# A change to a kernel

A Trainium2 kernel in raw Bass. Each change is traced through the code before it is run; then its result is given, and at the end why.

## The inputs

From the reference program:

~~~python
D_MODEL = 1024
BATCH = 1
SEQ = 256
DEPTH = 2
N_EVEN = (DEPTH + 1) // 2
N_ODD = DEPTH // 2
D_PLE = 256
D_FF = 2816
EPS = 1e-6
N_NORMS = 5
NEG_BIG = -1e30
F_MIN = 1e-6
LB_MAX = 0.999
A_HEADS = 8
A_HEAD_DIM = 64
A_WIDTH = A_HEADS * A_HEAD_DIM
A_CHUNK = 128
B_HEADS = 4
B_KEY_DIM = 128
B_VAL_DIM = 128
B_KW = B_HEADS * B_KEY_DIM
B_VW = B_HEADS * B_VAL_DIM
B_CHUNK = 64
EVEN_IN = 2 * A_WIDTH + 2 * B_KW + 2 * B_VW
EVEN_OUT = A_WIDTH + B_VW
C_HEADS = 8
C_NOPE = 128
C_ROPE = 64
C_V = 128
C_QK = C_NOPE + C_ROPE
Q_LORA = 384
KV_LORA = 256
ODD_IN = Q_LORA + KV_LORA + C_ROPE
ATTN_BLOCK = 128
ROPE_THETA = 10000.0
ATTN_SCALE = C_QK ** -0.5
DEPTH_2 = 1
ATTN_HEADS = 6
ATTN_HEAD_DIM = 64
ATTN_WIDTH = ATTN_HEADS * ATTN_HEAD_DIM
MOBA_BLOCK = 256
MOBA_TOPK = 3
MOBA_QUERY_CHUNK = 64
SSD_HEADS = 6
SSD_HEAD_DIM = 64
SSD_WIDTH = SSD_HEADS * SSD_HEAD_DIM
SSD_GROUPS = 2
SSD_STATE = 128
SSD_CONV = 4
SSD_CHUNK = 128
XBC_WIDTH = SSD_WIDTH + 2 * SSD_GROUPS * SSD_STATE
def setup_inputs(seed=0):
    out = dict(first_inputs(seed))
    for name, value in second_inputs(seed + 1).items():
        if name != "x":
            out[name + "_2"] = value
    return out
def setup_inputs(seed=0):
    import zlib
    import numpy as np
    out = dict(_drawn_inputs(seed))
    spreads = {}
    factors = {'gmlp_v_norm': 8.0,
     'gmlp_b_s': 8.0,
     'hgrn_out_norm': 8.0,
     'mla_q_a_norm': 8.0,
     'mla_kv_a_norm': 8.0,
     'mla_q_norm': 8.0,
     'mla_k_norm': 8.0,
     'conv_b_2': 7.12,
     'd_skip_2': 23.657,
     'ssd_norm_2': 15.111,
     'norm_ffn_2': 2.918,
     'norm_mix_2': 3.086,
     'dt_bias_2': 2.812,
     'a_log_2': 3.428,
     'pool_scale_2': 8.0}
    for name, (base, spread) in spreads.items():
        noise = np.random.default_rng([zlib.crc32(name.encode()), seed]).standard_normal(out[name].shape)
        drawn = base * np.exp(spread * noise) if base else spread * noise
        out[name] = __import__('jax').numpy.asarray(drawn.astype(out[name].dtype))
    for name, factor in factors.items():
        out[name] = (out[name] * factor).astype(out[name].dtype)
    return out
~~~

## The kernel

This version passes the check below. Parts that the changes do not touch are left out, as marked.

~~~python
import math
from contextlib import ExitStack
import concourse.bass as bass
from concourse import mybir
class Steps:
    def __init__(self, sem, names, calls=1):
        self.sem, self.names, self.calls, self.said = sem, names, calls, 0
    def after(self, name, call=0):
        return call * len(self.names) + self.names.index(name) + 1
    def done(self, instruction, name, call=0):
        self.said += 1
        assert self.said == self.after(name, call), (name, self.names[(self.said - 1) % len(self.names)])
        instruction.then_inc(self.sem, 1)
def build_block(nc, io, out):
    f32, f32r, i32 = mybir.dt.float32, mybir.dt.float32r, mybir.dt.int32
    ALU, ACT, AX = mybir.AluOpType, mybir.ActivationFunctionType, mybir.AxisListType
    P = 128
    T, D = io["x"].shape[1:]
    TT = T // P
    KT = D // P
    FF = io["ffn_w_gate"].shape[3]
    HC = 256
    NCH = FF // HC
    EPS = 1e-6
    assert T == 256 and D == 1024 and FF % HC == 0
    SLOT = 2048
    RING = 3
# ... lines 28 to 37 left out
    for name in PLAN:
        call_base.append([])
        bank_base.append([])
        for c, n in enumerate(FEATURES_OF[name]):
# ... lines 42 to 46 left out
    ROWS_A = 115
    CONVW, CONVB, ROWS_B = 0, 28, 35
    with ExitStack() as stack:
        def sb(name, shape, dt=f32):
            return stack.enter_context(nc.sbuf_tensor(name, shape, dt))
        def sem(name):
            return stack.enter_context(nc.semaphore(name))
        SPARE = 10240
        raw = sb("raw", [P, RING, SLOT])
        wh = sb("wh", [P, RING, SLOT], f32r)
        wl = sb("wl", [P, RING, SLOT], f32r)
        x = sb("x_rows", [P, TT, D])
        xn = sb("xn", [P, TT, D])
        hth = sb("hth", [P, KT, T], f32r)
        htl = sb("htl", [P, KT, T], f32r)
        silu_g = sb("silu_g", [P, TT, HC])
        prod = sb("prod", [P, TT, HC])
        prod_h = sb("prod_h", [P, 2, T], f32r)
        prod_l = sb("prod_l", [P, 2, T], f32r)
        r_diag = silu_g[:, 0, :].rearrange("p (t n) -> p t n", t=TT)
        ident = sb("ident", [P, P])
        rows_a = sb("rows_a", [P, P])
        rows_b = sb("rows_b", [P, P])
        cols = sb("cols", [P, ROWS_A])
        conv_cols = sb("conv_cols", [P, ROWS_B])
        r_row = sb("r_row", [P, T])
        ones = sb("ones", [P, P])
        mean_sq = sb("mean_sq", [P, TT])
        rstd = sb("rstd", [P, TT])
        minus_half = sb("minus_half", [P, 16])
        p_high = sb("p_high", [P, 2, T], f32r)
        p_low = sb("p_low", [P, 2, T], f32r)
# ... lines 79 to 82 left out
        vnorm = sb("vnorm", [P, 512])
        onorm = sb("onorm", [P, 128])
        qk_norm = sb("qk_norm", [P, 2, 64])
        ssd_gain = sb("ssd_gain", [P, 384])
        pool_gain = sb("pool_gain", [P, 256])
        dt_bias = sb("dt_bias", [P, 6])
        a_log = sb("a_log", [P, 6])
        d_skip = sb("d_skip", [P, 6])
        inv_freq = sb("inv_freq", [P, 32])
        pos_i = sb("pos_i", [P, TT], i32)
        lb = sb("lb", [P, 3, 4])
        with ExitStack() as lower:
            lower.enter_context(nc.sbuf_tensor("below_spare", [P, SPARE], f32))
            spare_h = lower.enter_context(nc.sbuf_tensor("spare_h", [P, 2, SLOT], f32r))
            spare_l = lower.enter_context(nc.sbuf_tensor("spare_l", [P, 2, SLOT], f32r))
        arena = sb("arena", [P, 20552])
        ps = stack.enter_context(nc.psum_tensor("ps", [P, 8, 512], f32))
        def bank(b, w=512):
            return ps[:, b, 0:w]
        raw_loaded = [sem(f"raw_loaded{r}") for r in range(RING)]
        first_loaded = [sem(f"first_loaded{j}") for j in range(2)]
        first_high = sem("first_high")
        first_low = sem("first_low")
        high_ready = sem("high_ready")
        split_ready = sem("split_ready")
        weights_used = sem("weights_used")
        x_loaded = sem("x_loaded")
        params_loaded = sem("params_loaded")
        gains_rows_loaded = sem("gains_rows_loaded")
        rows_loaded = sem("rows_loaded")
        ident_ready = sem("ident_ready")
        consts_ready = sem("consts_ready")
        cols_turned = sem("cols_turned")
        cols_ready = sem("cols_ready")
        x_ready = sem("x_ready")
# ... lines 118 to 148 left out
        def load_slot(sp, n, pieces):
            if n >= RING:
                sp.wait_ge(split_ready, n - RING + 1)
            assert len(pieces) == 2
            for dst, src in pieces:
                sp.dma_start(dst, src).then_inc(raw_loaded[n % RING], 16)
        def raw_view(n, k, w):
            return raw[:, n % RING, 0:k * w].rearrange("p (k n) -> p k n", k=k)
        width = [SLOT] * total
        for s, name in enumerate(PLAN):
# ... lines 159 to 165 left out
                    width[base[s] + 4 + j] = 4 * 262
        spare = {base[s] + u: u for s in range(1, len(PLAN)) if PLAN[s - 1] == "ple" for u in range(2)}
        def high_of(n):
            return spare_h[:, spare[n], :] if n in spare else wh[:, n % RING, :]
        def low_of(n):
# ... lines 171 to 195 stand in the diff
              .then_inc(split_ready, 1)
        class Ahead:
            def __init__(self, split):
                self.split, self.n = split, 0
            def through(self, eng, n):
                while self.n <= min(n, total - 1):
                    self.split(eng, self.n)
                    self.n += 1
            def before(self, eng, n):
                self.through(eng, n + RING - 1)
        act_ahead, dve_ahead = Ahead(split_high), Ahead(split_low)
        def take_slot(pe, n):
            pe.wait_ge(split_ready, n + 1)
# ... lines 209 to 217 left out
        def high_by(pe, s, c, banks_n):
            pe.wait_ge(cols_high, bank_base[s][c] + banks_n)
        def by_rows(outs, k, n, kk, w, first, last, off=0, cols_n=None):
            c = cols_n or w
            a, b = wh[:, n % RING, kk * w + off:kk * w + off + c], wl[:, n % RING, kk * w + off:kk * w + off + c]
            for tt in range(TT):
                m = product(outs[tt], hth[:, k, tt * P:(tt + 1) * P], htl[:, k, tt * P:(tt + 1) * P], a, b, first, last)
            return m
        def by_columns(o, k, n, kk, w, off, first, last):
            c = kk * w + off
            a, b = high_of(n)[:, c:c + P], low_of(n)[:, c:c + P]
            nc.tensor.matmul(o, b, hth[:, k, :], start=first, stop=False)
            nc.tensor.matmul(o, a, hth[:, k, :], start=False, stop=False)
            return nc.tensor.matmul(o, a, htl[:, k, :], start=False, stop=last)
        def project_out(pe, s, c, n, by_halves=True, rest=None, order=(0, 1, 2, 3)):
            for j in range(4):
                take_slot(pe, n + j)
                turned_by(pe, s, c, j + 1)
# ... lines 236 to 238 left out
                for i, (kk, half, tt) in enumerate(pieces):
                    k, at = 2 * order[j] + kk, kk * D + half * 512
                    m = product(bank(4 + 2 * tt + half), hth[:, k, tt * P:(tt + 1) * P], htl[:, k, tt * P:(tt + 1) * P],
                                wh[:, (n + j) % RING, at:at + 512], wl[:, (n + j) % RING, at:at + 512], j + kk == 0, j + kk == 4)
# ... lines 243 to 247 left out
        def load_square(sp, n, w, order=(0, 1, 2, 3)):
            v = w.rearrange("(k p) n -> p k n", p=P)
            for s, b in enumerate(order):
# ... lines 251 to 257 left out
        def rows_product(pe, n, outs, first_of=None, halfway=None, after_k=None):
            for half in range(2):
                take_slot(pe, n + half)
                for kk in range(4):
                    if first_of is not None and kk % 2 == 0:
                        turned_by(pe, first_of, 0, 2 * half + kk // 2 + 1)
# ... lines 264 to 270 left out
        def columns_product(pe, n, outs, w, first_of=None, halfway=None):
            for half in range(2):
                take_slot(pe, n + half)
                for kk in range(4):
                    if first_of is not None and kk % 2 == 0:
                        turned_by(pe, first_of, 0, 2 * half + kk // 2 + 1)
                    for j, o in enumerate(outs):
# ... lines 278 to 281 left out
        def turn_bank(b, n_k, src, to):
            for k in range(2 * b, min(2 * b + 2, n_k)):
                for tt in range(TT):
                    at = (k % 2) * T + tt * P
                    m = nc.tensor.transpose(ps[:, to, at:at + P], src[:, tt, k * P:(k + 1) * P], ident[:, :])
# ... lines 287 to 293 stand in the diff
        def turn_act(act, s, c, n_k, gain=None, banks=(0, 1, 2, 3), dst=None, part=None, order=(0, 1, 2, 3)):
            dst = hth if dst is None else dst
            for i in range(*(part or (0, (n_k + 1) // 2))):
                b = order[i]
                act.wait_ge(turned, bank_base[s][c] + i + 1)
                for k in range(2 * b, min(2 * b + 2, n_k)):
                    o = (k % 2) * T
                    g = 1.0 if gain is None else cols[:, gain + k:gain + k + 1]
                    m = nc.scalar.activation(dst[:, k, :], ps[:, banks[b], o:o + T], ACT.Copy, scale=g)
                m.then_inc(cols_high, 1)
        def turn_dve(dve, s, c, n_k, gain=None, banks=(0, 1, 2, 3), dst=None, dst_h=None, part=None, order=(0, 1, 2, 3)):
            dst = htl if dst is None else dst
            dst_h = hth if dst_h is None else dst_h
            for i in range(*(part or (0, (n_k + 1) // 2))):
                b = order[i]
                dve.wait_ge(cols_high, bank_base[s][c] + i + 1)
                for k in range(2 * b, min(2 * b + 2, n_k)):
                    o = (k % 2) * T
                    g = 1.0 if gain is None else cols[:, gain + k:gain + k + 1]
                    m = nc.vector.scalar_tensor_tensor(out=dst[:, k, :], in0=ps[:, banks[b], o:o + T], scalar=g,
                                                       in1=dst_h[:, k, :].bitcast(f32), op0=ALU.mult, op1=ALU.subtract)
                m.then_inc(cols_low, 1)
# ... lines 316 to 321 left out
        def turn_tile(pe, s, tt, u):
            pe.wait_ge(x_ready, 4 * (s - 1) + 2 * tt + u + 1)
            for k in range(4 * u, 4 * u + 4):
                m = nc.tensor.transpose(tile_turned(tt, u, k), x[:, tt, k * P:(k + 1) * P], ident[:, :])
            m.then_inc(turned, 1)
        def tile_act(act, s, tt, u, gain):
            act.wait_ge(turned, bank_base[s][0] + 2 * tt + u + 1)
            for k in range(4 * u, 4 * u + 4):
                m = nc.scalar.activation(hth[:, k, tt * P:(tt + 1) * P], tile_turned(tt, u, k), ACT.Copy,
                                         scale=cols[:, gain + k:gain + k + 1])
# ... lines 332 to 334 left out
        def tile_dve(dve, s, tt, u, gain):
            for k in range(4 * u, 4 * u + 4):
# ... lines 337 to 340 left out
                m = nc.vector.scalar_tensor_tensor(out=htl[:, k, tt * P:(tt + 1) * P], in0=tile_turned(tt, u, k),
                                                   scalar=cols[:, gain + k:gain + k + 1], in1=hth[:, k, tt * P:(tt + 1) * P].bitcast(f32),
                                                   op0=ALU.mult, op1=ALU.subtract)
# ... lines 344 to 346 left out
        def tile_by(pe, s, tt, k):
            if k == 0:
                pe.wait_ge(pair_low, TT * ples[s - 1] + tt + 1)
            if k in (2, 4):
                turned_by(pe, s, 0, 2 * tt + k // 4 + 1)
        def tile_high_by(pe, s, tt, k):
            if k == 0:
                pe.wait_ge(pair_high, TT * ples[s - 1] + tt + 1)
            else:
                high_by(pe, s, 0, 2 * tt + k // 4 + 1)
        def turned_by(pe, s, c, banks_n):
            pe.wait_ge(cols_low, bank_base[s][c] + banks_n)
        def half_tile(pe, s, tt, u):
            pe.wait_ge(x_ready, 4 * (s - 1) + 2 * tt + u + 1)
            for k in range(4 * u, 4 * u + 4):
                m = nc.tensor.transpose(ps[:, 2 * tt + u, (k % 4) * P:(k % 4 + 1) * P], x[:, tt, k * P:(k + 1) * P], ident[:, :])
            m.then_inc(turned, 1)
        def half_tile_act(act, s, tt, u, gain):
            act.wait_ge(turned, bank_base[s][0] + 2 * tt + u + 1)
            for k in range(4 * u, 4 * u + 4):
                m = nc.scalar.activation(hth[:, k, tt * P:(tt + 1) * P], ps[:, 2 * tt + u, (k % 4) * P:(k % 4 + 1) * P], ACT.Copy,
                                         scale=cols[:, gain + k:gain + k + 1])
# ... lines 369 to 371 left out
        def half_tile_dve(dve, s, tt, u, gain):
# ... lines 373 to 376 left out
            for k in range(4 * u, 4 * u + 4):
                m = nc.vector.scalar_tensor_tensor(out=htl[:, k, tt * P:(tt + 1) * P], in0=ps[:, 2 * tt + u, (k % 4) * P:(k % 4 + 1) * P],
                                                   scalar=cols[:, gain + k:gain + k + 1], in1=hth[:, k, tt * P:(tt + 1) * P].bitcast(f32),
                                                   op0=ALU.mult, op1=ALU.subtract)
            m.then_inc(cols_low, 1)
# ... lines 382 to 391 stand in the diff
                act_ahead.through(act, base[s] + 1)
            elif gain is not None:
                turn_act(act, s, 0, KT, gain, banks, part=(0, 2))
# ... lines 395 to 401 stand in the diff
                nc.scalar.activation(xn[:, tt, :], x[:, tt, :], ACT.Square, scale=1 / math.sqrt(D),
                                     accum_out=mean_sq[:, tt:tt + 1]).then_inc(sq_ready, 1)
        def norm_tiles_act(act, s, gain):
            for u in range(2):
                tile_act(act, s, 1, u, gain)
# ... lines 407 to 415 left out
            return 0 < s < len(PLAN) and PLAN[s] == "ffn" and PLAN[s - 1] != "ple"
        def turn_ahead(pe, s):
            if turned_ahead(s):
                for b in range(2):
                    turn_x(pe, s, b, FFN_BANKS[b])
# ... lines 421 to 430 stand in the diff
                dve_ahead.through(dve, base[s] + 1)
                for u in range(2):
                    half_tile_dve(dve, s, 1, u, gain)
            else:
                if not turned_ahead(s):
                    turn_dve(dve, s, 0, KT, gain, banks, part=(0, 2))
                dve_ahead.through(dve, base[s] + 1)
                turn_dve(dve, s, 0, KT, gain, banks, part=(2, 4))
        def rms(eng, s):
            eng.wait_ge(rstd_ready, TT * (s + 1))
        def rms_diagonals(dve, s, r):
            rms(dve, s)
            for tt in range(TT):
                m = nc.vector.tensor_scalar(r_diag[:, tt, :], ident[:, :], rstd[:, tt:tt + 1], None, ALU.mult)
# ... lines 445 to 454 left out
        def add_result(dve, s, scale):
            following = base[s] + SLOTS_OF[PLAN[s]]
            dve_ahead.through(dve, following)
            for half in range(2):
                if half == 0:
                    dve.wait_ge(half_ready, len([p for p in PLAN[:s] if p != "ple"]) + 1)
                else:
                    dve.wait_ge(weights_used, base[s] + SLOTS_OF[PLAN[s]])
                for tt in range(TT):
                    a = x[:, tt, half * 512:(half + 1) * 512]
                    nc.vector.scalar_tensor_tensor(out=a, in0=bank(4 + 2 * tt + half), scalar=scale, in1=a,
# ... lines 466 to 471 stand in the diff
            d = w_down.rearrange("(k p) n -> p k n", p=P)
            def gate_up(slot, half, c0):
                v = raw_view(slot, 4, 2 * HC)
                return [(v[:, :, 0:HC], g[:, 4 * half:4 * half + 4, bass.ds(c0, HC)]),
                        (v[:, :, HC:2 * HC], u[:, 4 * half:4 * half + 4, bass.ds(c0, HC)])]
            def down(slot, k0):
                v = raw_view(slot, 2, D)
                return [(v[:, j:j + 1, :], d[:, bass.ds(k0 + j, 1), :]) for j in range(2)]
            for j in range(2):
                if n == 0:
# ... lines 482 to 487 stand in the diff
                sp.wait_ge(raw_loaded[0], 32)
            with sp.Fori(0, NCH - 1) as i:
                for j in range(3):
                    sp.wait_ge(split_ready, i * 3 + (n + 2 + j - RING + 1))
                    pieces = gate_up(n + 2 + j, j, i * HC + HC) if j < 2 else down(n + 4, i * 2)
                    for dst, src in pieces:
                        sp.dma_start(dst, src).then_inc(raw_loaded[(n + 2 + j) % RING], 16)
# ... lines 495 to 497 left out
        def ffn_pe(pe, n, s, f):
            def gate_up(place, k, b=0):
                m = by_rows([bank(b), bank(b + 1)], k, place, k % 4, 2 * HC, k == 0, k == KT - 1)
                if k % 4 == 3:
                    m.then_inc(weights_used, 1)
            def down(place, first, last, halfway=None):
# ... lines 504 to 507 left out
                for i, (kk, tt, half) in enumerate(pieces):
                    at = kk * D + half * 512
                    m = product(bank(4 + 2 * tt + half), h[:, tt, kk * P:(kk + 1) * P], l[:, tt, kk * P:(kk + 1) * P],
                                wh[:, place % RING, at:at + 512], wl[:, place % RING, at:at + 512],
# ... lines 512 to 519 left out
            def turn_product(b=2):
                for tt in range(TT):
                    for kk in range(2):
                        at = tt * HC + kk * P
                        m = nc.tensor.transpose(ps[:, b, at:at + P], prod[:, tt, kk * P:(kk + 1) * P], ident[:, :])
                m.then_inc(prod_turned, 1)
            def turn_other_rows():
                pe.wait_ge(rows_loaded, 16 * ROWS_DMAS)
                nc.tensor.transpose(ps[:, 5, 0:ROWS_A], rows_a[0:ROWS_A, :], ident[0:ROWS_A, 0:ROWS_A])
                nc.tensor.transpose(ps[:, 5, P:P + ROWS_B], rows_b[0:ROWS_B, :], ident[0:ROWS_B, 0:ROWS_B]).then_inc(cols_turned, 1)
            def first_by_features(pe):
                if not turned_ahead(s):
# ... lines 532 to 557 stand in the diff
                    elif b in (0, 2) or s == 0:
                        take_slot(pe, n + b // 2)
# ... lines 560 to 568 stand in the diff
                    for u in range(2):
                        take_slot(pe, n + u)
                        w = [slice(kk * 2 * HC, (kk + 1) * 2 * HC) for kk in range(4)]
                        for group in (((0, 1), (2, 3)) if u == 0 else ((4, 5, 6, 7),)):
                            tile_high_by(pe, s, tt, group[0])
                            for k in group:
                                product_high(bank(tt), hth[:, k, t], high_of(n + u)[:, w[k % 4]], low_of(n + u)[:, w[k % 4]], k == 0)
                            tile_by(pe, s, tt, group[0])
                            for k in group:
                                m = product_low(bank(tt), htl[:, k, t], high_of(n + u)[:, w[k % 4]], k == KT - 1)
# ... lines 579 to 583 left out
            def chunk(c, first):
                for half in range(2):
                    pe.wait_ge(split_ready, c * 3 + (n + half))
# ... lines 587 to 589 left out
                pe.wait_ge(split_ready, c * 3 + (n + 2))
# ... lines 591 to 596 left out
            for half in range(2):
                take_slot(pe, n + 2 + half)
# ... lines 599 to 604 left out
            take_slot(pe, n + 4)
# ... lines 606 to 618 left out
            for half in range(2):
                take_slot(pe, n + 3 * c - 1 + half)
# ... lines 621 to 623 left out
            take_slot(pe, n + 3 * c + 1)
            down(n + 3 * c + 1, False, False, turn_last)
            pe.wait_ge(prod_low, (f + 1) * NCH)
            take_slot(pe, n + FFN_SLOTS - 1)
            down(n + FFN_SLOTS - 1, False, True)
        def ffn_act(act, n, s, f):
            def silu(used, b=0):
                act.wait_ge(weights_used, used)
                for tt in range(TT):
                    nc.scalar.activation(silu_g[:, tt, :], ps[:, b + tt, 0:HC], ACT.Silu, scale=rstd[:, tt:tt + 1]).then_inc(silu_ready, 1)
# ... lines 634 to 640 left out
            def high(c):
                act.wait_ge(blocks_moved, c * 16 + f * (NCH - 2) * 16)
                nc.scalar.activation(prod_tiles(prod_h), moved_tiles, ACT.Copy).then_inc(prod_high, 1)
            def high_turned(i, b, to):
                act.wait_ge(prod_turned, 2 * f + i)
                nc.scalar.activation(to[:, :, :], bank(b).rearrange("p (t k) -> p t k", t=TT), ACT.Copy)\
                  .then_inc(prod_high, 1)
            def split(c, j):
                r = (n + j) % RING
                act.wait_ge(raw_loaded[r], c * 32 + 32 * ((n + j) // RING + 1))
                act.wait_ge(weights_used, c * 3 + (n + j - RING + 1))
                nc.scalar.activation(wh[:, r, :], raw[:, r, :], ACT.Copy).then_inc(high_ready, 1)
# ... lines 653 to 659 left out
            if s == 0:
                act.wait_ge(cols_turned, 2)
                nc.scalar.activation(cols[:, MIX2:ROWS_A], ps[:, 5, MIX2:ROWS_A], ACT.Copy).then_inc(cols_ready, 1)
                nc.scalar.activation(conv_cols[:, :], ps[:, 5, P:P + ROWS_B], ACT.Copy).then_inc(cols_ready, 1)
# ... lines 664 to 689 left out
            if s + 1 in ple_of:
                turn_act(act, s + 1, 0, 2, dst=p_high, banks=(3,))
            act_ahead.before(act, n + FFN_SLOTS - 1)
        def ffn_dve(dve, n, s, f):
            def multiply(c, b=0):
                for tt in range(TT):
                    dve.wait_ge(silu_ready, c * TT + (f * NCH * TT + tt + 1))
                    m = nc.vector.scalar_tensor_tensor(out=prod[:, tt, :], in0=ps[:, b + tt, HC:2 * HC], scalar=rstd[:, tt:tt + 1],
# ... lines 698 to 703 left out
            def low(c):
                dve.wait_ge(prod_high, c + (f * NCH + 1))
                nc.vector.tensor_tensor(prod_tiles(prod_l), moved_tiles, prod_tiles(prod_h).bitcast(f32),
                                        ALU.subtract).then_inc(prod_low, 1)
            def low_turned(c, b, to, high):
                dve.wait_ge(prod_high, c + (f * NCH + 1))
                nc.vector.tensor_tensor(to[:, :, :], bank(b).rearrange("p (t k) -> p t k", t=TT),
                                        high[:, :, :].bitcast(f32), ALU.subtract).then_inc(prod_low, 1)
            def split(c, j):
                r = (n + j) % RING
                dve.wait_ge(high_ready, c * 3 + (n + j + 1))
                nc.vector.tensor_tensor(wl[:, r, :], raw[:, r, :], wh[:, r, :].bitcast(f32), ALU.subtract)\
                  .then_inc(split_ready, 1)
# ... lines 717 to 722 left out
            if s == 0:
                dve.wait_ge(cols_ready, 3)
                nc.vector.tensor_tensor(lb[:, 0, :], cols[:, LB:LB + 4], cols[:, LB:LB + 4], ALU.subtract).then_inc(lb_steps, 1)
            multiply(0)
            if s == 0:
# ... lines 728 to 730 left out
                dve_link(dve, nc.vector.tensor_tensor(lb[:, 0, :], lb[:, 2, :], lb[:, 2, :], ALU.subtract))
# ... lines 732 to 753 left out
            if s + 1 in ple_of:
                turn_dve(dve, s + 1, 0, 2, dst=p_low, dst_h=p_high, banks=(3,))
# ... lines 756 to 760 left out
        last_h, last_l = hth[:, KT - 2:KT, :], htl[:, KT - 2:KT, :]
# ... lines 762 to 768 left out
        final_sq = arena[:, 1024:1024 + TT * D].rearrange("p (t n) -> p t n", t=TT)
        last_sq = arena[:, 4096:4097]
# ... lines 771 to 777 left out
        p_rows = arena[:, 0:TT * HC].rearrange("p (t n) -> p t n", t=TT)
        ple_sq = arena[:, 1024:1024 + TT * D].rearrange("p (t n) -> p t n", t=TT)
        gained = arena[:, 5120:5120 + TT * D].rearrange("p (t n) -> p t n", t=TT)
        ple_ms = arena[:, 4096:4096 + 2 * TT]
        ple_warm = arena[:, 4104:4105]
        ple_rs = arena[:, 4100:4100 + TT]
        gain_row = arena[:, 8192:8192 + D]
# ... lines 785 to 795 left out
        def ple_pe(pe, s, l):
# ... lines 797 to 799 left out
            turned_by(pe, s, 0, 1)
            take_slot(pe, n)
            for tt in range(TT):
                for kk in range(2):
                    for half in range(2):
                        c = kk * D + half * 512
                        m = product(bank(2 * tt + half), p_high[:, kk, tt * P:(tt + 1) * P], p_low[:, kk, tt * P:(tt + 1) * P],
                                    wh[:, n % RING, c:c + 512], wl[:, n % RING, c:c + 512], kk == 0, kk == 1)
# ... lines 808 to 811 left out
            turned_by(pe, s, 1, 4)
            def gate_piece(j, kk, half, tt):
                k, at, r = 2 * j + kk, kk * D + half * 512, (n + 1 + j) % RING
                return product(bank(4 + 2 * tt + half), hth[:, k, tt * P:(tt + 1) * P], htl[:, k, tt * P:(tt + 1) * P],
                               wh[:, r, at:at + 512], wl[:, r, at:at + 512], k == 0, k == KT - 1)
            for j in range(2):
                take_slot(pe, n + 1 + j)
# ... lines 819 to 823 left out
            for tt in range(TT):
                for j in (2, 3):
                    take_slot(pe, n + 1 + j)
# ... lines 827 to 829 left out
                    for i, (kk, half) in enumerate(pieces):
# ... lines 831 to 839 left out
            else:
# ... lines 841 to 843 left out
                for _ in range(30):
                    nc.tensor.transpose(ps[:, 4, 0:P], ident[:, :], ident[:, :])
        def ple_act(act, s, l):
            n = base[s]
            turn_act(act, s, 1, KT, GAINS + (5 * l + 3) * KT, PLE_BANKS)
# ... lines 849 to 854 left out
            def part(tt, half):
                return xn[:, tt, half * 512:(half + 1) * 512]
            def sigmoid(tt, half):
# ... lines 858 to 861 left out
                ple_gate.done(nc.scalar.activation(part(tt, half), bank(4 + 2 * tt + half), ACT.Sigmoid, scale=rstd[:, tt:tt + 1]),
                              f"sigmoid{tt}{half}", l)
            def squares(tt, half):
                act.wait_ge(ple_vector.sem, ple_vector.after(f"product{tt}{half}", l))
                at = 2 * tt + half
                ple_gate.done(nc.scalar.activation(ple_sq[:, tt, half * 512:(half + 1) * 512], part(tt, half), ACT.Square,
# ... lines 868 to 896 left out
        def ple_dve(dve, s, l):
            n = base[s]
            turn_dve(dve, s, 1, KT, GAINS + (5 * l + 3) * KT, PLE_BANKS, part=(0, 2))
            dve_ahead.through(dve, n + 1)
            turn_dve(dve, s, 1, KT, GAINS + (5 * l + 3) * KT, PLE_BANKS, part=(2, 4))
# ... lines 902 to 906 left out
            def gain(tt):
                for half in range(2):
                    o = slice(half * 512, (half + 1) * 512)
                    dve.wait_ge(ple_vector.sem, ple_vector.after(f"product{tt}{half}", l))
                    ple_vector.done(nc.vector.tensor_tensor(gained[:, tt, o], xn[:, tt, o], gain_row[:, o], ALU.mult), f"gained{tt}{half}", l)
            def add(tt):
                dve.wait_ge(ple_rstd.sem, ple_rstd.after(f"rstd{tt}", l))
                dve.wait_ge(ple_vector.sem, ple_vector.after(f"gained{tt}1", l))
                for half in range(2):
                    o = slice(half * 512, (half + 1) * 512)
# ... lines 917 to 921 left out
            gain(0)
# ... lines 923 to 927 left out
            gain(1)
# ... lines 929 to 931 left out
        class Arena:
            def __init__(self):
                self.at = 0
            def __call__(self, n, pattern=None, **sizes):
                v = arena[:, self.at:self.at + n]
                self.at += n
                assert self.at <= arena.shape[1], self.at
                return v.rearrange(pattern, **sizes) if pattern else v
        def repeated(v, axis, n):
            v = v.unsqueeze(axis)
            return v.broadcast_to([n if i == axis else d for i, d in enumerate(v.shape)])
# ... lines 943 to 959 left out
        e_z = [ar(H * T, "p (h t) -> p h t", h=H) for _ in LEVELS]
# ... lines 961 to 1712 left out
        def mla_dve(dve, s):
# ... lines 1714 to 1729 left out
            rest, part = 2 * math.pi, 6.28125
            for _ in range(3):
                dve_link(dve, nc.vector.scalar_tensor_tensor(out=m_ang, in0=m_n, scalar=-part, in1=m_ang, op0=ALU.mult, op1=ALU.add))
                rest -= part
                part = math.ldexp(round(math.ldexp(rest, 20)), -20) if _ == 0 else rest
# ... lines 1735 to 1921 left out
        def hybrid_pe(pe, s):
# ... lines 1923 to 2033 left out
            def out_piece(k, half, tts=range(TT)):
                at, r = (k % 2) * D + half * 512, OUT_PLACE[k] % RING
                for tt in tts:
                    c = column.get(k, k)
                    m = product(bank(4 + 2 * tt + half), hth[:, c, tt * P:(tt + 1) * P], htl[:, c, tt * P:(tt + 1) * P],
                                wh[:, r, at:at + 512], wl[:, r, at:at + 512], k == 6, k == 3)
# ... lines 2040 to 2046 left out
            def attn_turn(h):
                pe.wait_ge(HA_ACT.sem, HA_ACT.after(f"probs{h}"))
                for j in range(3):
                    m = nc.tensor.transpose(ps[:, 2, j * P:(j + 1) * P], h_probs[h % 2][:, j * P:(j + 1) * P], ident[:, :])
# ... lines 2051 to 2064 left out
            def attn_rows(j):
                pe.wait_ge(HA_DVE.sem, HA_DVE.after(f"rows{2 * j + 1}"))
                for tt in range(TT):
                    at = T + tt * P
                    m = nc.tensor.transpose(ps[:, 3, at:at + P], xn[:, tt, j * P:(j + 1) * P], ident[:, :])
                HA_PE.done(m, f"rows_turned{j}")
            take_slot(pe, n + 12)
# ... lines 2072 to 2091 left out
            take_slot(pe, n + 13)
# ... lines 2093 to 2107 left out
            take_slot(pe, n + 14)
# ... lines 2109 to 2113 left out
            take_slot(pe, n + 15)
            r = OUT_PLACE[2] % RING
            places = [(column[k], tt, slice((k % 2) * D, (k % 2) * D + 512)) for k in (2, 3) for tt in range(TT)]
            for c, tt, w in places:
                product_high(bank(4 + 2 * tt), hth[:, c, tt * P:(tt + 1) * P], wh[:, r, w], wl[:, r, w], False)
            pe.wait_ge(HA_DVE.sem, HA_DVE.after("rest_low"))
            for c, tt, w in places:
                m = product_low(bank(4 + 2 * tt), htl[:, c, tt * P:(tt + 1) * P], wh[:, r, w], c == column[3])
# ... lines 2122 to 2125 left out
        def hybrid_act(act, s):
# ... lines 2127 to 2132 left out
            for tt in range(TT):
                m = nc.scalar.activation(h_prow[:, tt, :], ps[:, 4 + tt, SH:SH + HC], ACT.Copy, scale=rstd[:, tt:tt + 1])
# ... lines 2135 to 2142 left out
            HY_ACT.done(scaled_rows(h_u[:, :, 1024:1536], 0, ACT.Copy), "u2")
# ... lines 2144 to 2146 left out
            nc.scalar.activation(h_xs, ps[:, 2:4, 0:3 * P], ACT.Copy)
            HY_ACT.done(nc.scalar.activation(h_b, ps[:, 2:4, 3 * P:4 * P], ACT.Copy), "xs_rows")
# ... lines 2149 to 2152 left out
            HY_ACT.done(scaled_rows(h_u[:, :, 0:512], 4, ACT.Copy), "u0")
# ... lines 2154 to 2159 left out
            HY_ACT.done(nc.scalar.activation(h_qkt[:, 0:4, :], ps[:, 0:2, :], ACT.Copy), "qk_cols")
            act.wait_ge(weights_used, n + 12)
            HY_ACT.done(scaled_rows(h_u[:, :, 512:1024], 6, ACT.Copy), "u1")
            act.wait_ge(HY_PE.sem, HY_PE.after("pool_turned"))
            HY_ACT.done(nc.scalar.activation(hth[:, 6:8, :].rearrange("p k t -> p (k t)"), bank(3), ACT.Copy), "pool_high")
            act.wait_ge(HY_PE.sem, HY_PE.after("k_turned"))
            HY_ACT.done(nc.scalar.activation(h_qkt[:, 4:6, :].rearrange("p k t -> p (k t)"), bank(2), ACT.Copy), "k_cols")
# ... lines 2167 to 2173 left out
            def columns(h):
                act.wait_ge(HA_PE.sem, HA_PE.after(f"turned{h}"))
                HA_ACT.done(nc.scalar.activation(h_probs_t[h % 2], bank(2, 3 * P), ACT.Copy), f"columns{h}")
            def row_high(j):
                act.wait_ge(HA_PE.sem, HA_PE.after(f"rows_turned{j}"))
                HA_ACT.done(nc.scalar.activation(hth[:, j, :], ps[:, 3, T:2 * T], ACT.Copy), f"row_high{j}")
# ... lines 2180 to 2189 left out
            HA_ACT.done(nc.scalar.activation(hth[:, 2:4, :].rearrange("p k t -> p (k t)"), bank(0), ACT.Copy), "ssd_high")
            act.wait_ge(HA_PE.sem, HA_PE.after("rest_turned"))
            HA_ACT.done(nc.scalar.activation(hth[:, 4:6, :].rearrange("p k t -> p (k t)"), bank(1), ACT.Copy), "rest_high")
            act_ahead.before(act, n + 15)
        def hybrid_pool(pool, s):
# ... lines 2195 to 2208 left out
            for g, w in enumerate((2, 4, 8, 16)):
# ... lines 2210 to 2219 left out
        def hybrid_dve(dve, s):
# ... lines 2221 to 2225 left out
            def convolve(ks):
                done = {}
                for j in range(CONV):
                    for k in ks:
# ... lines 2230 to 2266 left out
            for g in range(4):
                dst, w = h_sum[g % 2], 2 ** g
                dve_link(dve, nc.vector.tensor_tensor(dst[:, :, PADP:PADP + T], src[:, :, PADP:PADP + T], src[:, :, PADP - w:PADP - w + T], ALU.add))
                rows = slice(64 * (g % 2), 64 * (g % 2) + 64)
                d = h_diff[rows, g // 2, :]
                dve_link(dve, nc.vector.tensor_tensor(d, dst[rows, g // 2, PADP:PADP + T], h_count[rows, g // 2, :], ALU.mult))
                m = nc.vector.tensor_tensor(d, d, h_p[rows, g // 2, PADP:PADP + T], ALU.subtract)
# ... lines 2274 to 2303 left out
            dve_link(dve, nc.vector.tensor_tensor(h_decay, acb, repeated(h_acum, 2, P), ALU.subtract))
# ... lines 2305 to 2319 left out
            def low(k, n_k, src):
                return nc.vector.tensor_tensor(htl[:, k:k + n_k, :].rearrange("p k t -> p (k t)"), src,
                                               hth[:, k:k + n_k, :].bitcast(f32).rearrange("p k t -> p (k t)"), ALU.subtract)
# ... lines 2323 to 2391 left out
        PARAM_ROWS = [(rows_a, GAINS, io["norm_gains"].rearrange("l n (k p) -> (l n k) p", p=P)),
# ... lines 2393 to 2402 left out
        def load_rows(q, which):
            for dst, at, v in which:
                q.dma_start(dst[at:at + v.shape[0], :], v).then_inc(gains_rows_loaded if v is PARAM_ROWS[0][2] else rows_loaded, 16)
# ... lines 2406 to 2413 left out
        ROWS_DMAS, PARAM_DMAS = len(PARAM_ROWS) - 1, 10
        HD = D // 2
        def final_dve(dve):
# ... lines 2417 to 2429 left out
            normed(0, slice(0, D), "rstd0")
            normed(1, slice(0, HD), "rstd1")
            normed(1, slice(HD, D), "rstd1")
        def final_act(act):
            for tt, o, at, name in ((0, slice(0, D), mean_sq[:, 0:1], "0"), (1, slice(0, HD), mean_sq[:, 1:2], "1a"),
                                    (1, slice(HD, D), last_sq, "1b")):
# ... lines 2436 to 2442 left out
                pool_link(pool, nc.gpsimd.tensor_scalar(v, v, EPS, None, ALU.add))
                if tt == 1:
                    pool.wait_ge(FIN_ACT.sem, FIN_ACT.after("square1b"))
                    pool_link(pool, nc.gpsimd.tensor_tensor(v, v, last_sq, ALU.add))
                FIN_POOL.done(nc.gpsimd.tensor_tensor(rstd[:, tt:tt + 1], v, minus_half[:, 0:1], ALU.pow), f"rstd{tt}")
# ... lines 2448 to 2455 stand in the diff
                    even_load(sp, s)
                if name == "mla":
                    mla_load(sp, s)
                if name == "hybrid":
                    hybrid_load(sp, s)
# ... lines 2461 to 2469 left out
            for i, (tt, o) in enumerate(((0, slice(0, D)), (1, slice(0, HD)), (1, slice(HD, D)))):
# ... lines 2471 to 2474 left out
        def _(pool):
            pool_link(pool, nc.gpsimd.memset(ident[:, :], 0.0))
            nc.gpsimd.affine_select(out=ident[:, :], in_=ident[:, :], compare_op=ALU.not_equal, fill=1.0, base=0,
                                    pattern=[[-1, P]], channel_multiplier=1).then_inc(ident_ready, 1)
            pool_link(pool, nc.gpsimd.memset(minus_half[:, :], -0.5))
            for j in range(32):
# ... lines 2481 to 2486 stand in the diff
                    load_repeated(pool)
                if name == "even":
                    even_pool(pool, s)
                if name == "mla":
                    mla_pool(pool, s)
                if name == "hybrid":
                    hybrid_pool(pool, s)
                if name == "ple":
                    ple_pool(pool, s, ples[s])
# ... lines 2496 to 2502 stand in the diff
            for s, name in enumerate(PLAN):
                if name == "even":
                    even_act(act, s)
                if name == "mla":
                    mla_act(act, s)
# ... lines 2508 to 2519 left out
        def _(dve):
            dve.wait_ge(cols_ready, 1)
            dve.wait_ge(consts_ready, 2)
            for s, name in enumerate(PLAN):
# ... lines 2524 to 2532 left out
                    ple_dve(dve, s, ples[s])
                if name == "ffn":
                    ffn_dve(dve, base[s], s, fs[s])
            final_dve(dve)
# ... lines 2537 to 2543 stand in the diff
            for s, name in enumerate(PLAN):
                if name == "even":
                    even_pe(pe, s)
                if name == "mla":
# ... lines 2548 to 2559 left out
def kernel(**inputs):
# ... lines 2561 to 2564 left out
    arrays, io = {}, {}
    for name in INPUTS:
        a = np.ascontiguousarray(inputs[name])
        arrays["in_" + name] = a
        io[name] = nc.dram_tensor("in_" + name, a.shape, mybir.dt.from_np(a.dtype), kind="ExternalInput").ap()
# ... lines 2570 to 2573 left out
~~~

## The check

Each version is built for the chip and then run in the instruction-level simulator with its race detector on. The run must end, and the outputs must be finite and agree with the reference within bounds. A version can fail by a data race, a semaphore race, a deadlock, NaN or inf, wrong values, a read of memory that it has not written, or a refusal by the build. The simulator fills memory that was never written with NaN and refuses most reads of bytes that still belong to an earlier tile.

## Change 1, to the kernel above

~~~diff
--- before.py
+++ after.py
@@ -171,25 +171,22 @@
             return spare_l[:, spare[n], :] if n in spare else wl[:, n % RING, :]
         def first_part(t, n, j):
             return t[:, n, j * SLOT // 2:(j + 1) * SLOT // 2]
+        def split_high_part(act, n, j):
+            loaded, done = ((first_loaded[n], first_high), (raw_loaded[n], high_ready))[j]
+            act.wait_ge(loaded, 32)
+            nc.scalar.activation(first_part(wh, n, j), first_part(raw, n, j), ACT.Copy).then_inc(done, 1)
+        def split_low_part(dve, n, j):
+            ready, done = ((first_high, first_low), (high_ready, split_ready))[j]
+            dve.wait_ge(ready, n + 1)
+            nc.vector.tensor_tensor(first_part(wl, n, j), first_part(raw, n, j), first_part(wh, n, j).bitcast(f32),
+                                    ALU.subtract).then_inc(done, 1)
         def split_high(act, n):
-            if n < 2:
-                act.wait_ge(first_loaded[n], 32)
-                nc.scalar.activation(first_part(wh, n, 0), first_part(raw, n, 0), ACT.Copy).then_inc(first_high, 1)
-                act.wait_ge(raw_loaded[n], 32)
-                nc.scalar.activation(first_part(wh, n, 1), first_part(raw, n, 1), ACT.Copy).then_inc(high_ready, 1)
-                return
             act.wait_ge(raw_loaded[n % RING], 32 * (n // RING + 1))
             if n >= RING and n not in spare:
                 act.wait_ge(weights_used, n - RING + 1)
             nc.scalar.activation(high_of(n)[:, 0:width[n]], raw[:, n % RING, 0:width[n]], ACT.Copy)\
               .then_inc(high_ready, 1)
         def split_low(dve, n):
-            if n < 2:
-                for j, (ready, done) in enumerate(((first_high, first_low), (high_ready, split_ready))):
-                    dve.wait_ge(ready, n + 1)
-                    nc.vector.tensor_tensor(first_part(wl, n, j), first_part(raw, n, j), first_part(wh, n, j).bitcast(f32),
-                                            ALU.subtract).then_inc(done, 1)
-                return
             dve.wait_ge(high_ready, n + 1)
             nc.vector.tensor_tensor(low_of(n)[:, 0:width[n]], raw[:, n % RING, 0:width[n]],
                                     high_of(n)[:, 0:width[n]].bitcast(f32), ALU.subtract)\
@@ -287,7 +284,7 @@
             m.then_inc(turned, 1)
         def turn_x(pe, s, b, to):
             if s == 0:
-                pe.wait_ge(x_loaded, 16 * TT)
+                pe.wait_ge(x_loaded, 16 * TT * (b // 2 + 1))
             else:
                 pe.wait_ge(x_ready, 4 * (s - 1) + (3 + b // 2 if PLAN[s - 1] == "ple" else 2 * (b // 2 + 1)))
             turn_bank(b, KT, x, to)
@@ -382,10 +379,14 @@
         def norm_act(act, s, gain, banks=(0, 1, 2, 3)):
             if s == 0:
                 turn_act(act, s, 0, KT, gain, banks, part=(0, 1))
-                act_ahead.through(act, 0)
-                turn_act(act, s, 0, KT, gain, banks, part=(1, 3))
-                act_ahead.through(act, 1)
+                split_high_part(act, 0, 0)
+                turn_act(act, s, 0, KT, gain, banks, part=(1, 2))
+                split_high_part(act, 0, 1)
+                turn_act(act, s, 0, KT, gain, banks, part=(2, 3))
+                split_high_part(act, 1, 0)
                 turn_act(act, s, 0, KT, gain, banks, part=(3, 4))
+                split_high_part(act, 1, 1)
+                act_ahead.n = 2
             elif PLAN[s] == "hybrid":
                 for u in range(2):
                     half_tile_act(act, s, 1, u, gain)
@@ -395,7 +396,7 @@
                 act_ahead.through(act, base[s] + 1)
                 turn_act(act, s, 0, KT, gain, banks, part=(2, 4))
             if s == 0:
-                act.wait_ge(x_loaded, 16 * TT)
+                act.wait_ge(x_loaded, 32 * TT)
             else:
                 act.wait_ge(x_ready, 4 * s)
             for tt in range(TT):
@@ -421,10 +422,14 @@
         def norm_dve(dve, s, gain, banks=(0, 1, 2, 3)):
             if s == 0:
                 turn_dve(dve, s, 0, KT, gain, banks, part=(0, 1))
-                dve_ahead.through(dve, 0)
-                turn_dve(dve, s, 0, KT, gain, banks, part=(1, 3))
-                dve_ahead.through(dve, 1)
+                split_low_part(dve, 0, 0)
+                turn_dve(dve, s, 0, KT, gain, banks, part=(1, 2))
+                split_low_part(dve, 0, 1)
+                turn_dve(dve, s, 0, KT, gain, banks, part=(2, 3))
+                split_low_part(dve, 1, 0)
                 turn_dve(dve, s, 0, KT, gain, banks, part=(3, 4))
+                split_low_part(dve, 1, 1)
+                dve_ahead.n = 2
             elif PLAN[s] == "hybrid":
                 for u in range(2):
                     half_tile_dve(dve, s, 0, u, gain)
@@ -466,6 +471,10 @@
                                                    op0=ALU.mult, op1=ALU.add).then_inc(x_ready, 1)
                 if half == 0 and turned_ahead(s + 1):
                     turn_dve(dve, s + 1, 0, KT, FFN_GAIN[fs[s + 1]], FFN_BANKS, part=(0, 2))
+        def load_x(sp, half):
+            for tt in range(TT):
+                o = slice(half * 512, half * 512 + 512)
+                sp.dma_start(x[:, tt, o], io["x"][0, tt * P:(tt + 1) * P, o]).then_inc(x_loaded, 16)
         def ffn_load(sp, n, w_gate, w_up, w_down):
             g = w_gate.rearrange("(k p) n -> p k n", p=P)
             u = w_up.rearrange("(k p) n -> p k n", p=P)
@@ -482,6 +491,8 @@
                     for i, (part, loaded) in enumerate(((slice(0, 2), first_loaded[j]), (slice(2, 4), raw_loaded[j]))):
                         for dst, src in gate_up(j, j, 0):
                             sp.dma_start(dst[:, part, :], src[:, part, :]).then_inc(loaded, 16)
+                    if j == 0:
+                        load_x(sp, 1)
                 else:
                     load_slot(sp, n + j, gate_up(n + j, j, 0))
             if n == 0:
@@ -532,26 +543,33 @@
                     turn_x(pe, s, 0, FFN_BANKS[0])
                     turn_x(pe, s, 1, FFN_BANKS[1])
                 if s == 0:
+                    for b in range(2):
+                        w = [slice(kk * 2 * HC, (kk + 1) * 2 * HC) for kk in (2 * b, 2 * b + 1)]
+                        ks = (2 * b, 2 * b + 1)
+                        high_by(pe, s, 0, b + 1)
+                        if b == 0:
+                            pe.wait_ge(first_high, 1)
+                        else:
+                            pe.wait_ge(high_ready, 1)
+                        for k in ks:
+                            for tt in range(TT):
+                                nc.tensor.matmul(bank(tt), hth[:, k, tt * P:(tt + 1) * P], wh[:, 0, w[k % 2]], start=k == 0, stop=False)
+                        turned_by(pe, s, 0, b + 1)
+                        for k in ks:
+                            for tt in range(TT):
+                                nc.tensor.matmul(bank(tt), htl[:, k, tt * P:(tt + 1) * P], wh[:, 0, w[k % 2]], start=False, stop=False)
+                        if b == 0:
+                            pe.wait_ge(first_low, 1)
+                        else:
+                            take_slot(pe, 0)
+                        for k in ks:
+                            for tt in range(TT):
+                                m = nc.tensor.matmul(bank(tt), hth[:, k, tt * P:(tt + 1) * P], wl[:, 0, w[k % 2]], start=False, stop=False)
+                    m.then_inc(weights_used, 1)
                     turn_x(pe, s, 2, FFN_BANKS[2])
                     turn_x(pe, s, 3, FFN_BANKS[3])
-                if s == 0:
-                    high_by(pe, s, 0, 1)
-                    pe.wait_ge(first_high, 1)
-                    w = [slice(kk * 2 * HC, (kk + 1) * 2 * HC) for kk in range(2)]
-                    for k in range(2):
-                        for tt in range(TT):
-                            nc.tensor.matmul(bank(tt), hth[:, k, tt * P:(tt + 1) * P], wh[:, 0, w[k]], start=k == 0, stop=False)
-                    turned_by(pe, s, 0, 1)
-                    for k in range(2):
-                        for tt in range(TT):
-                            nc.tensor.matmul(bank(tt), htl[:, k, tt * P:(tt + 1) * P], wh[:, 0, w[k]], start=False, stop=False)
-                    pe.wait_ge(first_low, 1)
-                    for k in range(2):
-                        for tt in range(TT):
-                            nc.tensor.matmul(bank(tt), hth[:, k, tt * P:(tt + 1) * P], wl[:, 0, w[k]], start=False, stop=False)
-                    turn_other_rows()
                 for b in range(4):
-                    if s == 0 and b == 0:
+                    if s == 0 and b < 2:
                         continue
                     if s == 0 and b == 2:
                         pe.wait_ge(first_low, b // 2 + 1)
@@ -560,9 +578,11 @@
                     turned_by(pe, s, 0, b + 1)
                     for k in (2 * b, 2 * b + 1):
                         gate_up(n + b // 2, k)
-                    if b == 0 and s > 0:
+                    if b == 0:
                         turn_x(pe, s, 2, FFN_BANKS[2])
                         turn_x(pe, s, 3, FFN_BANKS[3])
+                if s == 0:
+                    turn_other_rows()
             def first_by_tiles(pe):
                 for tt in range(TT):
                     t = slice(tt * P, (tt + 1) * P)
@@ -2448,8 +2468,7 @@
         block = stack.enter_context(nc.Block())
         @block.sync
         def _(sp):
-            for tt in range(TT):
-                sp.dma_start(x[:, tt, :], io["x"][0, tt * P:(tt + 1) * P, :]).then_inc(x_loaded, 16)
+            load_x(sp, 0)
             for s, name in enumerate(PLAN):
                 n, f = base[s], fs[s]
                 if name == "even":
@@ -2481,6 +2500,7 @@
                 m = nc.gpsimd.memset(inv_freq[:, j:j + 1], 10000.0 ** (-2 * j / 64))
             m.then_inc(consts_ready, 1)
             nc.gpsimd.memset(ones[:, :], 1.0).then_inc(consts_ready, 1)
+            load_rows(pool, PARAM_ROWS[1:])
             for s, name in enumerate(PLAN):
                 norm_pool(pool, s)
                 if s == 0:
@@ -2496,7 +2516,9 @@
             final_pool(pool)
         @block.scalar
         def _(act):
-            load_rows(act, PARAM_ROWS)
+            load_rows(act, PARAM_ROWS[:1])
+            act.wait_ge(ident_ready, 1)
+            nc.scalar.activation(cols[:, 0:1], ident[:, 0:1], ACT.Copy)
             act.wait_ge(cols_turned, 1)
             nc.scalar.activation(cols[:, 0:MIX2], ps[:, 7, 0:MIX2], ACT.Copy).then_inc(cols_ready, 1)
             act.wait_ge(cols_ready, 1)
@@ -2537,7 +2559,7 @@
         @block.tensor
         def _(pe):
             pe.wait_ge(ident_ready, 1)
-            for _ in range(24):
+            for _ in range(16):
                 nc.tensor.transpose(ps[:, 7, 0:P], ident[:, :], ident[:, :])
             pe.wait_ge(gains_rows_loaded, 16)
             nc.tensor.transpose(ps[:, 7, 0:MIX2], rows_a[0:MIX2, :], ident[0:MIX2, 0:MIX2]).then_inc(cols_turned, 1)
~~~

### Trace

1. The diff, in order.
- `split_high`/`split_low`: the `n < 2` branches go. `split_high_part` and `split_low_part` take over, on `first_loaded[n]`/`raw_loaded[n]`, `first_high`/`high_ready` and `first_low`/`split_ready`.
- `turn_x`, s == 0: the wait on `x_loaded` goes from 32 to `32 * (b // 2 + 1)`.
- `norm_act`/`norm_dve`, s == 0: halves of slots 0 and 1 are split between turned banks, then `n = 2` is set on the Ahead objects.
- Square's wait: `32 * TT` = 64.
- `load_x`: x arrives as two 512-column halves, two DMAs each, all on `x_loaded`.
- `ffn_load`: `load_x(sp, 1)` after slot 0's DMAs.
- `ffn_pe`: slot 0's products are written out for b = 0, 1, and banks 2 and 3 are turned afterwards. `turn_other_rows` (bank 5) comes last.
- Sync block: `load_x(sp, 0)`. Pool: `load_rows(pool, PARAM_ROWS[1:])`. ACT: `PARAM_ROWS[:1]` plus a one-column copy into `cols`. PE: 16 warm-up transposes.

2. Part splits: does each semaphore reach the same values? ACT runs (0,0), (0,1), (1,0), (1,1). `first_high` goes to 1 then 2, and `high_ready` to 1 then 2. DVE waits `ready >= n + 1`: first_high 1, high_ready 1, first_high 2, high_ready 2. Each is raised by the matching part of ACT. `first_low` and `split_ready` also end at 2. With `n = 2`, a later `through` starts at slot 2 and repeats nothing. This closes.

3. Could the new order of PE, ACT and DVE deadlock? PE turns banks 0 and 1, then needs cols_high 1, first_high 1, cols_low 1, first_low 1, cols_high 2, high_ready 1, cols_low 2 and split_ready 1. ACT produces the high ones (`cols_high`, `first_high`, `high_ready`) with turn 0, part (0,0), turn 1, part (0,1). Only then does it ask for `turned` 3. DVE has the same order. None of these needs turned bank 2, so PE reaches `turn_x(..., 2, ...)`. No cycle.

4. Products of slot 0, by hand. For b = 0, ks = (0, 1) and w holds columns 0:512 and 512:1024. For b = 1, ks = (2, 3) and w holds 1024:1536 and 1536:2048, picked by `k % 2`. `start` is true only for k = 0, once in bank(0) and once in bank(1). All three partial products appear: high×high, low×high, high×low. The last matmul increments `weights_used` once, as `gate_up` did at k = 3. For b = 2 and 3, `gate_up` continues with slot 1 and stops at k = 7. Values and counts close.

5. `turn_other_rows` now follows `turned_by(pe, s, 0, 4)`, so ACT and DVE have finished with all the turned banks before bank 5 is written. ACT still waits for `cols_turned` 2. The down-product guard on bank 5 is in lines left out. Its PE order after this transpose is unchanged.

6. Row loads: `v is PARAM_ROWS[0][2]` still holds under slicing, so the gains DMA gives 16 to `gains_rows_loaded`. The other ROWS_DMAS DMAs, now on Pool, give their increments to `rows_loaded`, and PE waits for the full total. A plain copy from Pool is legal, and Pool waits on nothing new first. Closed.

7. ACT warm copy: `cols[:, 0:1]` is written after `ident_ready` 1, and its source is initialised. The later write of `cols[:, 0:MIX2]` is by the same engine. Is that write-after-write ordered? The Trainium skill's TensorE page calls the ACT queue strict FIFO, and its warning on the VectorE page concerns a read after a write. No engine reads column 0 before `cols_ready` 1, which only the second write raises. Nothing printed shows a reader of the first value. A small risk remains in how the detector treats the pair.

8. x coverage: half 0 writes x[:, 0:2, 0:512] and half 1 writes x[:, 0:2, 512:1024]. Banks b = 0, 1 turn k = 0..3, columns 0:512. Banks b = 2, 3 turn columns 512:1024. The mapping is right, and Square needs all four DMAs, hence 64. As a total, 4 × 16 = 64 is exact, so that wait closes.

9. Is the partial wait of 32 exact? SP issues:
- `load_x(sp, 0)`: two DMAs, each `then_inc(x_loaded, 16)`;
- slot 0: four DMAs on `first_loaded[0]` and `raw_loaded[0]`;
- `if j == 0: load_x(sp, 1)`: two more DMAs on `x_loaded`.

Between the first and last pair SP has no wait. The first printed one in this path, `sp.wait_ge(raw_loaded[0], 32)`, follows the j loop. All four x DMAs can therefore be in flight together.

10. The Trainium skill's DMA page says that each SDMA engine posts its own +1 and that completion is not FIFO per issuing engine. Two in-flight DMAs sharing a semaphore can fill each other's count. Take half-0 tile 0 at 16, half-0 tile 1 at 15 with one engine late, and half-1 tile 0 at 1 from a faster engine. `x_loaded` then reads 32. PE passes `wait_ge(x_loaded, 32)` and transposes x[:, 1, 0:128] while some partitions of tile 1 are missing.

11. Does another wait shield it? Before `turn_x(pe, 0, 0, ...)`, PE has waited on `ident_ready` and `gains_rows_loaded`, which is an ACT queue DMA. Neither is tied to x. SP's issue of half 1 depends on no PE or ACT progress. The old wait of 32 covered every x DMA and so could not be met partially. The kernel separates `first_loaded` from `raw_loaded`, and `gains_rows_loaded` from `rows_loaded`, for partial waits of this kind. `x_loaded` has no such split now.

12. Weighing: the splits, products, bank order and row loads close. The warm copy into `cols` is a weak suspicion. The wait of 32 on `x_loaded` can be met by increments of different DMAs, and it stands at PE's first turn of x, the earliest use. A detector that tracks which increments can meet a wait should report it on any schedule. A stale read of x would be its consequence. The forecast is a semaphore race on `x_loaded`.

Verdict before the run: it fails with a semaphore race (chance of passing: 12 in 100).

### Result

The version failed with a semaphore race.

~~~text
SemaphoreRace: PE (I-3342) waits for semaphore $110 x_loaded >= 32, which can be met by SP (I-52) (incremented it to 16), SP (I-53) (incremented it to 32) and also by SP (I-58) (incremented it to 48), SP (I-59) (incremented it to 64): on hardware the wait may pass after either.
~~~

## Trying a fix

Steps 9 and 10 found it: I-3342 is PE's wait for 32 in `turn_x`, I-52 and I-53 are the half-0 DMAs, I-58 and I-59 the half-1 DMAs. The repair can give half 1 its own semaphore; SP need not be held back.

~~~diff
--- before.py
+++ after.py
@@ -108,4 +108,5 @@
         weights_used = sem("weights_used")
         x_loaded = sem("x_loaded")
+        x_rest_loaded = sem("x_rest_loaded")
         params_loaded = sem("params_loaded")
         gains_rows_loaded = sem("gains_rows_loaded")
@@ -285,5 +286,5 @@
         def turn_x(pe, s, b, to):
             if s == 0:
-                pe.wait_ge(x_loaded, 16 * TT * (b // 2 + 1))
+                pe.wait_ge(x_loaded if b < 2 else x_rest_loaded, 16 * TT)
             else:
                 pe.wait_ge(x_ready, 4 * (s - 1) + (3 + b // 2 if PLAN[s - 1] == "ple" else 2 * (b // 2 + 1)))
@@ -397,5 +398,6 @@
                 turn_act(act, s, 0, KT, gain, banks, part=(2, 4))
             if s == 0:
-                act.wait_ge(x_loaded, 32 * TT)
+                act.wait_ge(x_loaded, 16 * TT)
+                act.wait_ge(x_rest_loaded, 16 * TT)
             else:
                 act.wait_ge(x_ready, 4 * s)
@@ -475,5 +477,5 @@
             for tt in range(TT):
                 o = slice(half * 512, half * 512 + 512)
-                sp.dma_start(x[:, tt, o], io["x"][0, tt * P:(tt + 1) * P, o]).then_inc(x_loaded, 16)
+                sp.dma_start(x[:, tt, o], io["x"][0, tt * P:(tt + 1) * P, o]).then_inc(x_rest_loaded if half else x_loaded, 16)
         def ffn_load(sp, n, w_gate, w_up, w_down):
             g = w_gate.rearrange("(k p) n -> p k n", p=P)
~~~

Each semaphore now receives two increments of 16, and each wait asks for all 32, so no other DMA can fill the count. Banks 0 and 1 read only half 0, banks 2 and 3 only half 1, and Square waits for both. One semaphore is added. The remaining risks are the unordered pair of writes to `cols[:, 0:1]` on ACT and a left-out line that uses `x_loaded`. Both look smaller than the fault removed. Chance of passing: 80 in 100.

The patched version failed with a data race.

~~~text
RaceCondition: Single-core race (core 0)
WRITE(cols) without proper synchronization with prior op WRITE(cols) which is Activation instruction #2, but this WRITE is only synchronized with Activation instructions through #0.
Prior Instruction I-847 : ACT Activation wait:S[ident_ready]>=1 out=[dt.float32@cols_set:[[115, 128], [1, 1]]] in=[dt.float32@ident_set:[[128, 128], [1, 1]], 0, 1, 0] func=ActivationFunctionType.Copy 
Current Instruction I-849 : ACT Activation wait:S[cols_turned]>=1 out=[dt.float32@cols_set:[[115, 128], [1, 80]]] in=[dt.float32@ps_set+3584:[[4096, 128], [1, 80]], 0, 1, 0] func=ActivationFunctionType.Copy  update:S[cols_ready]++1
~~~

### A second try, on top of the first

The first fault is gone: no message names `x_loaded`, and a second fault that it hid now shows. I-847 is the warm copy that change 1 added, writing one column of `cols` from `ident`. I-849 is ACT's later copy of 80 columns from bank 7 into `cols[:, 0:MIX2]`, so column 0 is written twice. The copy raises no semaphore. `ident_ready` and `cols_turned` come from Pool and PE and say nothing of its completion, hence ACT is synchronized only through #0 where #2 is needed. This is the pair that step 7 took for a small risk. The repair can put the warm copy's completion before I-849. `cols_ready` cannot carry it, since its counts release other waits. A semaphore of its own can, and the early copy keeps its place.

~~~diff
--- before.py
+++ after.py
@@ -115,4 +115,5 @@
         consts_ready = sem("consts_ready")
         cols_turned = sem("cols_turned")
+        cols_warm = sem("cols_warm")
         cols_ready = sem("cols_ready")
         x_ready = sem("x_ready")
@@ -2521,5 +2522,6 @@
             load_rows(act, PARAM_ROWS[:1])
             act.wait_ge(ident_ready, 1)
-            nc.scalar.activation(cols[:, 0:1], ident[:, 0:1], ACT.Copy)
+            nc.scalar.activation(cols[:, 0:1], ident[:, 0:1], ACT.Copy).then_inc(cols_warm, 1)
+            act.wait_ge(cols_warm, 1)
             act.wait_ge(cols_turned, 1)
             nc.scalar.activation(cols[:, 0:MIX2], ps[:, 7, 0:MIX2], ACT.Copy).then_inc(cols_ready, 1)
~~~

ACT cannot start I-849 until the warm copy has completed, and `cols_ready` is still raised only by the real data, so every reader of column 0 follows both writes. The new semaphore has one increment and one wait, with no other engine involved, so no cycle arises. A second semaphore is added to the total. The remaining risk is a third fault in the reordered first chunk or the Pool row loads, whose left-out lines cannot be checked. Chance of passing: 83 in 100.

The patched version passed the check.

The run confirms both repairs together: neither the `x_loaded` race nor the write pair on `cols` is reported. The first try's run already showed the x repair closing its fault. The patched version was not run on a chip. The patch cures both faults and undoes no part of the change. It gives up only that ACT could pass its warm copy before that copy had completed; the writes to column 0 need that order in the check.

## Why change 1 failed

The rule for x is in the first message ("can be met by"): a wait for part of a semaphore's total names no particular DMA while later ones on it can be in flight that are ordered neither after that wait nor after the completion of the DMAs that it counts. The Trainium skill's DMA page agrees, since a DMA's 16 increments come from engines that finish independently. Before the change only two DMAs raised `x_loaded`, so 32 was the full total. A chip could read stale x. That page reports such stale reads on trn2, but this kernel was not run there.

The second rule is in the data race message: an ACT write over bytes that ACT wrote before needs a wait or an explicit drain that covers the completion of the first write. Program order on ACT does not count as one in the check. This does not extend to TensorE matmul and transpose writes from one row tile: the 16 warm-up transposes all write `ps[:, 7, 0:P]` with no wait between them, and the version that has them passes. Before the change the copy from bank 7 was the only printed ACT write to column 0, so there was no pair to order.

The trace in hindsight. The forecast was right. Steps 9 and 10 decided it: no SP wait between the pairs, and 16 + 15 + 1 = 32 with one engine of tile 1 late. The message confirms the four increments 16, 32, 48, 64. The patched version keeps the part splits, the written-out products, the bank order and the Pool row loads, so in the simulator those doubts close. Step 7's doubt, the early write to `cols[:, 0:1]`, is settled too: with the x semaphores repaired the check reported that pair as a data race, and with `cols_warm` the version passed. Strict FIFO order on the ACT queue, on which that step leaned, did not satisfy the detector, so the risk deserved more weight than "small". Steps 5 and 6 rested partly on lines left out (`FFN_BANKS`, the down-product guard, `PARAM_ROWS`).

To carry over. When one load is cut into parts that are waited for separately, check that each partial wait equals the full total of its own semaphore, unless the later DMAs are ordered after that wait, or after the completion of the DMAs that it counts, as when the issuing engine itself waits for them first. When an engine other than TensorE overwrites what it wrote earlier, look for a wait or an explicit drain that covers the first write's completion; on ACT, queue order alone did not pass the check.
